# A change to a kernel

A Trainium2 kernel in Tile. Each change is traced through the code before it is run; then its result is given, and at the end why.

## The inputs

From the reference program:

~~~python
D_MODEL = 1024
BATCH = 1
SEQ = 512
DEPTH = 2
CTX_LEN = 256
GRID_W = 64
HEAD_DIM = 64
N_MOD = 9
D_FF = 2816
EPS = 1e-6
NEG_INF = -1e30
NA_HEADS = 4
NA_WIN_H_MAX = 8
NA_WIN_W = 16
NA_QCB = 16
NA_KCB = 32
NA_WIDTH = NA_HEADS * HEAD_DIM
POOL_WINDOWS = (2, 4, 8, 16)
POOL_GROUPS = 4
POOL_WIDTH = 256
POOL_GC = POOL_WIDTH // POOL_GROUPS
GQA_Q_HEADS = 8
GQA_KV_HEADS = 2
GQA_GROUP = GQA_Q_HEADS // GQA_KV_HEADS
GQA_QB = 128
GQA_Q_WIDTH = GQA_Q_HEADS * HEAD_DIM
GQA_KV_WIDTH = GQA_KV_HEADS * HEAD_DIM
ROPE_THETA = 10000.0
OFF_A_Q = 0
OFF_A_K = OFF_A_Q + NA_WIDTH
OFF_A_V = OFF_A_K + NA_WIDTH
OFF_B_U = OFF_A_V + NA_WIDTH
OFF_C_Q = OFF_B_U + POOL_WIDTH
OFF_C_K = OFF_C_Q + GQA_Q_WIDTH
OFF_C_V = OFF_C_K + GQA_KV_WIDTH
D_IN = OFF_C_V + GQA_KV_WIDTH
D_MIX = NA_WIDTH + POOL_WIDTH + GQA_Q_WIDTH
DEPTH_2 = 1
D_ATTN = D_MODEL // 2
N_HEADS = D_ATTN // HEAD_DIM
DILATED_GROUPS = ((128, 1), (512, 4), (2048, 16))
N_GROUPS = len(DILATED_GROUPS)
HYENA_ORDER = 2
def setup_inputs(seed=0):
    out = dict(first_inputs(seed))
    for name, value in second_inputs(seed + 1).items():
        if name != "x":
            out[name + "_2"] = value
    return out
def setup_inputs(seed=0):
    import zlib
    import numpy as np
    out = dict(_drawn_inputs(seed))
    spreads = {}
    factors = {'na_rpb': 8.0,
     'q_norm_g': 8.0,
     'k_norm_g': 8.0,
     'b_ada_2': 22.942,
     'b_in_2': 46.972,
     'conv_b_2': 54.204,
     'filt_freq_2': 5.054,
     'filt_bias_2': 5.985,
     'b_out_2': 8.0,
     'ln_b_2': 5.916}
    for name, (base, spread) in spreads.items():
        noise = np.random.default_rng([zlib.crc32(name.encode()), seed]).standard_normal(out[name].shape)
        drawn = base * np.exp(spread * noise) if base else spread * noise
        out[name] = __import__('jax').numpy.asarray(drawn.astype(out[name].dtype))
    for name, factor in factors.items():
        out[name] = (out[name] * factor).astype(out[name].dtype)
    return out
~~~

## The kernel

This version passes the check below. Parts that the changes do not touch are left out, as marked.

~~~python
import math
from contextlib import ExitStack, nullcontext
from itertools import chain
import numpy as np
import concourse.bass as bass
import concourse.tile as tile
from concourse import mybir
F32 = mybir.dt.float32
F32R = mybir.dt.float32r
I32 = mybir.dt.int32
AF = mybir.ActivationFunctionType
OP = mybir.AluOpType
AX = mybir.AxisListType
PSUM = bass.MemoryType.PSUM
DRAM = bass.MemoryType.DRAM
D = 1024
NX, NCTX = 512, 256
NT = NX + NCTX
KB = 8
# ... lines 20 to 22 left out
EPS = 1e-6
# ... lines 24 to 33 left out
class Net:
# ... lines 35 to 39 left out
        if self._dump is not None and name in self._dump:
            self.nc.sync.dma_start(self._dump[name], ap)
    def setup(self):
        tc, nc, a, es = self.tc, self.nc, self.a, self.es
        self.cp = es.enter_context(tc.tile_pool(name="cp", bufs=1))
# ... lines 45 to 61 left out
        nc.vector.memset(self.eps, EPS)
# ... lines 63 to 65 left out
        for i, n in enumerate(("c", "c_ctx")):
# ... lines 67 to 74 left out
        self.sqacc = cp.tile([128, NT], F32, name="sqacc")
# ... lines 76 to 91 left out
    def ada(self, n):
        nc, a = self.nc, self.a
        if n < 18:
            src, v = a["w_ada"][n // 9][:, (n % 9) * D:(n % 9 + 1) * D], slice(0, 2 if n < 14 else 1)
            boff = VEC["b_ada"] + 8 * n
        else:
            src, v = a["w_ada_2"][0][:, (n - 18) * D:(n - 17) * D], slice(2, 3)
            boff = VEC["b_ada_2"] + 8 * (n - 18)
        src = src.rearrange("(k p) c -> p k c", p=128)
        vs = range(3)[v]
        acc = self.dp and [self.dp.tile([128, 1024], F32, name=f"acc{i}", tag=f"acc{i}", bufs=1) for i in range(len(vs))]
        for k in range(KB):
            raw = self.fp.tile([128, 1024], F32, name="rawf", tag="rawf", bufs=self.nraw)
            nc.sync.dma_start(raw, src[:, k])
            if acc:
                for i, x in enumerate(vs):
                    if k:
                        nc.vector.scalar_tensor_tensor(acc[i], raw, self.cond[:, k, x:x + 1], acc[i], op0=OP.mult, op1=OP.add)
                    else:
                        nc.vector.tensor_scalar(acc[i], raw, self.cond[:, k, x:x + 1], None, op0=OP.mult)
            else:
                if k == 0:
                    ps = self.pd.tile([128, 512], F32, name="pad", tag="ada")
                for g in range(4):
                    nc.tensor.matmul(ps[32 * g:32 * g + 32, :256], self.cond[:, k], raw[:, 256 * g:256 * g + 256],
                                     start=k == 0, stop=k == 7, tile_position=(0, 32 * g))
            if k < 7:
                yield
        if acc:
            ps = self.pd.tile([128, 512], F32, name="pad", tag="ada")
            for i, x in enumerate(vs):
                for g in range(4):
                    nc.tensor.matmul(ps[32 * g:32 * g + 32, :256], self.pick[:, x], acc[i][:, 256 * g:256 * g + 256],
                                     start=i == 0, stop=i == len(vs) - 1, tile_position=(0, 32 * g))
        s = self.t512()[:, :256]
        nc.vector.tensor_copy(s, ps[:, :256])
        pt = self.pa.tile([128, 512], F32, name="padt", tag="aux")
        for b in range(2):
            nc.tensor.transpose(pt[:, 128 * b:128 * b + 128], s[:, 128 * b:128 * b + 128], self.ident)
        m = v.stop - v.start
        for b in range(2):
            nc.vector.tensor_tensor(
                self.mod[:, n, :, :m].rearrange("p (g b) v -> p g b v", b=2)[:, :, b],
                pt[:, 128 * b:128 * b + 128].rearrange("p (g w) -> p g w", g=4)[:, :, v],
                self.vec[:, boff:boff + 8].rearrange("p (g b) -> p g b", b=2)[:, :, b].unsqueeze(2).to_broadcast([128, 4, m]),
                OP.add)
    def ada_now(self, n):
        for _ in self.ada(n):
            pass
# ... lines 141 to 146 left out
    def product(self):
        return self.pm.tile([128, 512], F32, name="mm", tag="mm")
    def fill_chunk(self):
        while self.fillers and self.begun:
            self.fill()
    def fill(self, n=1):
        for _ in range(n):
            if self.fillers:
                self.begun = True
                if next(self.fillers[0], "end") == "end":
                    self.fillers.pop(0)
                    self.begun = False
    def streams(self, ctx=True):
        return (("x", 0, NX), ("c", NX, NCTX)) if ctx else (("x", 0, NX),)
    def t512(self):
        return self.tp.tile([128, 512], F32, name="t512", tag="t512", bufs=2)
    def parts(self, ctx):
        return ((0, 0, NX // 2), (0, NX // 2, NX // 2)) + (((1, NX, NCTX),) if ctx else ())
    def square(self, j, c0, n, eng=None):
        nc = self.nc
        if j == 0:
            nc.scalar.activation(self.sqacc[:, c0:c0 + n], self.h[:, j, c0:c0 + n], AF.Square)
            return
        for c in range(c0, c0 + n, 256):
            cs = slice(c, c + 256)
            sq = self.tp.tile([128, 256], F32, name="sq", tag="sq", bufs=2)
            nc.scalar.activation(sq, self.h[:, j, cs], AF.Square)
            (eng or nc.vector).tensor_tensor(self.sqacc[:, cs], self.sqacc[:, cs], sq, OP.add)
    def rstd_rows(self, src, c0, n, eps):
        nc = self.nc
        nt = n // 128
        ps = self.pa.tile([128, 512], F32, name="pms", tag="aux")
        for t in range(nt):
            nc.tensor.matmul(ps[:, t:t + 1], src[:, c0 + 128 * t:c0 + 128 * t + 128], self.ones[:, :1], start=True, stop=True)
        ms = self.tp.tile([128, 4], F32, name="ms", tag="ms", bufs=2)
        nc.vector.tensor_scalar(ms[:, :nt], ps[:, :nt], 1.0 / D, eps, op0=OP.mult, op1=OP.add)
        r = self.tp.tile([128, 4], F32, name="rs", tag="rs", bufs=2)
        nc.gpsimd.tensor_tensor(r[:, :nt], ms[:, :nt], self.mhalf[:, :nt], OP.pow)
        pb = self.pa.tile([128, 512], F32, name="prs", tag="aux")
        for t in range(nt):
            nc.tensor.transpose(pb[:, 128 * t:128 * t + 128], r[:, t:t + 1].to_broadcast([128, 128]), self.ident)
        return pb
    def open_aT(self, side, n=NT):
        self.aside = side
        self.aes = ExitStack()
        p = self.pool(self.aes, f"aT{self.nc.get_next_instruction_name()}", side=side)
        self.aT = tuple(p.tile([128, KB, n], F32R, name=f"aT{x}") for x in "hl")
        self.wes = ExitStack()
        self.W = self.pool(self.wes, f"W{self.nc.get_next_instruction_name()}", side=side)
# ... lines 196 to 208 stand in the diff
            t = t2[:, 256 * (j % 2):256 * (j % 2) + n]
            nc.vector.scalar_tensor_tensor(t, self.h[:, j, c0:c0 + n], gs[:, j:j + 1], pb[:, :n], op0=OP.mult, op1=OP.mult)
            sh = self.mod[:, ch, j, v:v + 1]
            hi, lo = (x[:, j, c0:c0 + n] for x in self.aT)
            nc.scalar.activation(hi, t, AF.Identity, bias=sh)
            nc.vector.scalar_tensor_tensor(lo, t, sh, hi.bitcast(F32), op0=OP.add, op1=OP.subtract)
    def early(self):
        return self.tc.high_priority(offset=AHEAD)
    def defer(self, fn, depth=2):
        self.late.append(fn)
        while len(self.late) > depth:
            self.late.pop(0)()
    def flush(self):
        while self.late:
            self.late.pop(0)()
    def split(self, hi, lo, src, eng=None):
        self.hi = self.nc.scalar.activation(hi, src, AF.Copy)
        return (eng or self.nc.vector).tensor_tensor(lo, src, hi.bitcast(F32), OP.subtract)
    def mm3(self, ps, w, a, first, last):
        mm = self.nc.tensor.matmul
        mm(ps, w[0], a[0], start=first, stop=False)
        mm(ps, w[0], a[1], start=False, stop=False)
        mm(ps, w[1], a[0], start=False, stop=last)
    def ffn(self, l, i, up, down, ctx, hand_over, beside=None):
        nc, aT = self.nc, self.aT
        ch = 9 * l + 3 * i
        parts = self.parts(ctx)
        whole = ((0, 0, NX), (1, NX, NCTX)) if ctx else ((0, 0, NX),)
        nt = NT if ctx else NX
        splits, nb = (SPLITS, 4) if ctx else (LAST_SPLITS, 5)
        self.nraw = 2
        hg = []
        with ExitStack() as es:
            self.fp = fp = self.pool(es, f"fp{l}{i}")
            down_pool = lambda: self.pool(es, f"dp{l}{i}", side="right" if beside else "left")
            dp = None if beside else down_pool()
            self.dp = dp if ctx else None
            def up_weights(f, pool=None):
                W = [[x.rearrange("p (k c) -> p k c", k=KB) for x in self.weights(up[f][:, 1024 * ab:1024 * ab + 1024], pool, eng=nc.gpsimd if f < 2 and ab else None)]
                     for ab in range(2)]
                return W, (fp.tile([128, nt], F32R, name="uh", tag="uh", bufs=nb), fp.tile([128, nt], F32R, name="ul", tag="ul", bufs=nb))
            def up_part(W, u, part):
                _, c0, n = part
                ps = []
                for ab in range(2):
                    p = self.product()
# ... lines 255 to 258 left out
                s = fp.tile([128, 512], F32, name="sil", tag="sil", bufs=1 if beside else 2)
# ... lines 260 to 262 left out
            def down_weights(f):
                raw = fp.tile([128, D], F32, name="rawf", tag="rawf", bufs=self.nraw)
# ... lines 265 to 268 left out
            def down_part(wd, us, part, fin):
                v, c0, n = part
# ... lines 271 to 274 left out
                for j in range(KB):
                    p = self.product()
# ... lines 277 to 281 left out
                    if fin:
                        self.square(j, c0, n)
            f0, pend = 0, None
            for n in splits[:-1]:
                us, wd = [], []
                for f in range(f0, f0 + n):
                    if f == 0 and not beside:
                        two = [up_weights(g) for g in range(2)]
                        for ps in (parts[:-1], parts[-1:]):
                            for W, u in two:
                                for part in ps:
                                    done, hi = up_part(W, u, part), self.hi
                        us += [u for W, u in two]
                    elif f > 1 or beside:
                        W, u = up_weights(f)
                        for part in (parts if f == 0 else whole):
                            done, hi = up_part(W, u, part), self.hi
# ... lines 299 to 307 left out
                    if f == f0 and pend is not None:
                        for part in whole:
                            down_part(*pend, part, False)
# ... lines 311 to 325 left out
            for part in parts:
                for W, u in Wu:
                    up_part(W, u, part)
                down_part(*pend, part, False)
                down_part(wd, [u for W, u in Wu], part, True)
                hand_over(part)
    def na_bias_scratch(self, l):
# ... lines 333 to 336 left out
        for ty, off in enumerate((0, -8, -16)):
# ... lines 338 to 356 left out
    def rope_tables(self, l):
# ... lines 358 to 361 left out
        for i, n in enumerate(("q_norm_g", "k_norm_g")):
# ... lines 363 to 368 left out
        for i in range(2):
            for s, gg in enumerate((g, gs)):
                nc.vector.tensor_tensor(tab[:, i, :, s], tab[:, i, :, s], gg[:, i].unsqueeze(1).to_broadcast([128, 4, 64]), OP.mult)
        return tab, g
    def head_norm(self, ps, nh, t, which, out):
# ... lines 374 to 380 left out
        nc.vector.tensor_scalar(ss[:, :nh], ss[:, :nh], 1.0 / 64, EPS, op0=OP.mult, op1=OP.add)
# ... lines 382 to 423 left out
    def pv_two(self, P, n, v, st, t, own=0):
# ... lines 425 to 427 left out
        if not odd:
            st["PT"] = [[self.ap.tile([128, 3, 2, 128], F32, name="PT", tag="PT", bufs=4) for _ in range(0, n, step)] for b in range(2)]
        st.setdefault("v", {})[odd] = v
        for b in range(2):
            for g, c0 in enumerate(range(0, n, step)):
# ... lines 433 to 452 left out
    def normalise(self, P, sm, act=False):
# ... lines 454 to 456 left out
        if act:
            nc.scalar.activation(P, P, AF.Copy, scale=r)
        else:
            nc.vector.tensor_scalar(P, P, r, None, op0=OP.mult)
    def soft(self, S, n, act=False):
# ... lines 462 to 464 left out
        nc.vector.tensor_reduce(nm, S, AX.X, OP.max, negate=True)
        P = self.ap.tile([128, 768], F32, name="P", tag="P", bufs=4)[:, :n]
        nc.scalar.activation(P, S, AF.Exp, bias=nm, accum_out=sm)
# ... lines 468 to 475 left out
    def pipeline(self, tasks, depth, beside=iter(()), steps=(), deep=None):
        n = len(tasks)
        ahead = depth
        def fill(m):
            for _ in range(steps[m] if m < len(steps) else 0):
                next(beside, None)
# ... lines 482 to 485 left out
        for m, t in enumerate(tasks):
# ... lines 487 to 495 left out
        for _ in beside:
            pass
    def stack_q(self, dst, a, b, src):
        nc = self.nc
        lo = self.wp.tile(list(src.shape), F32R, name="ql", tag="ql", bufs=2)
        for h, d in ((slice(0, 64), a), (slice(64, 128), b)):
            nc.scalar.activation(dst(d, h), src[h], AF.Copy)
            nc.vector.tensor_tensor(lo[h], src[h], dst(d, h).bitcast(F32), OP.subtract)
        nc.gpsimd.dma_start(dst(a, slice(64, 128)), lo[0:64])
        self.stacked = nc.gpsimd.dma_start(dst(b, slice(0, 64)), lo[64:128])
    def scores(self, S, q, ks, kl):
        for c, k in ks:
            n = k.stop - k.start
            for i, x in enumerate(kl):
                self.nc.tensor.matmul(S[:, c:c + n], q, x[:, k], start=i == 0, stop=i == 1)
    def mix(self, l, qctx, hand_over):
        nc, tc, a = self.nc, self.tc, self.a
        ch = 9 * l
        mm = nc.tensor.matmul
        aT, near = self.aT, self.aside
        far = "left" if near == "right" else "right"
        with ExitStack() as es, ExitStack() as fs, ExitStack() as rs:
# ... lines 518 to 528 left out
            with ExitStack() as ws:
                self.wp = self.pool(ws, f"wp{l}", side=near)
                unit = lambda i: self.unit(a["w_in"][l, i])
                def tok_major(W, tiles, ev):
                    for t in tiles:
                        p = self.product()
# ... lines 535 to 537 left out
                def feat_major(i, st, ev):
                    W = unit(i)
                    for b in range(2):
                        for nm, c0, n in st:
                            p = self.product()
# ... lines 543 to 546 left out
                def ev_kv(t, p):
# ... lines 548 to 550 left out
                    ts = slice(128 * t, 128 * t + 128)
                    def ev(pt):
                        for b in range(2):
                            h = slice(64 * b, 64 * b + 64)
# ... lines 555 to 568 left out
                def ev_qa(b, p, nm, c0, n):
                    if nm == "x":
                        nc.scalar.activation(qaT[:, b, :NX].rearrange("p (j r c) -> p r j c", j=4, c=16),
                                             p.rearrange("p (r j c) -> p r j c", j=4, c=16), AF.Copy, scale=0.125)
                    else:
                        nc.scalar.activation(qaT[:, b, NX:], p, AF.Copy, scale=0.125)
# ... lines 575 to 607 left out
            with ExitStack() as ats:
# ... lines 609 to 623 left out
                for j, c0 in enumerate((0, 8, 24, 32)):
# ... lines 625 to 645 left out
            parts = self.parts(qctx)
            def out_block(W, j, part, fin):
                v, c0, n = part
                p = self.product()
                for m, k in enumerate((4, 5, 6, 7, 2, 3, 0, 1)):
# ... lines 651 to 653 left out
                self.square(j, c0, n)
            late = []
            for j in range(KB):
                W = [x.rearrange("p (k c) -> p k c", k=KB) for x in self.weights(a["w_out"][l, j // 2][:, 1024 * (j % 2):1024 * (j % 2) + 1024])]
                if j < 5:
                    for part in (((0, 0, NX), (1, NX, NCTX)) if qctx else ((0, 0, NX),)):
                        out_block(W, j, part, False)
                else:
                    late.append(W)
            for part in parts:
                for j, W in enumerate(late):
                    out_block(W, 5 + j, part, True)
                hand_over(part)
# ... lines 667 to 672 left out
    def gqa_tasks(self, QS, KS, vc, oT, perm):
        tasks = []
        for i in range(4):
            st = {}
            for t in range(4):
                d = {}
                ts = slice(128 * t, 128 * t + 128)
                def scores(i=i, ts=ts, d=d):
                    d["S"] = []
                    for b in range(2):
                        S = self.ps.tile([128, 1024], F32, name="S", tag="s")
                        self.scores(S, QS[:, 2 * i + b, ts], [(0, slice(0, 512)), (512, slice(512, NT))], (KS[:, b], KS[:, 2 + b]))
# ... lines 685 to 695 left out
    def ctx_tasks(self, QS, KS, vc, qaT, kaT, va, oT):
        mm = self.nc.tensor.matmul
        tasks = []
        for i in range(6):
            st = {}
            for t in range(2):
                d = {}
                ts = slice(NX + 128 * t, NX + 128 * t + 128)
                def scores(i=i, ts=ts, d=d):
                    S = self.ps.tile([128, 1024], F32, name="S", tag="s")
                    for b in range(2):
                        r = slice(64 * b, 64 * b + 64)
                        if i < 4:
                            self.scores(S, QS[:, 2 * i + b, ts], [(512 * b, slice(NX, NT))], (KS[:, b], KS[:, 2 + b]))
                        else:
                            mm(S[:, 512 * b:512 * b + NCTX], qaT[r, i - 4, ts], kaT[r, i - 4, NX:], start=True, stop=True)
# ... lines 712 to 726 left out
    def na_tasks(self, qaT, kaT, va, vj, nab, oT, perm):
        nc = self.nc
        mm = nc.tensor.matmul
        tasks = []
        for p in range(2):
            st = {}
            for j in range(4):
# ... lines 734 to 736 left out
                def scores(j=j, p=p, c0=c0, d=d):
                    S = d["S"] = self.ps.tile([128, 1024], F32, name="S", tag="s")
                    rr = [slice(64 * b, 64 * b + 64) for b in range(2)]
                    for b, r in enumerate(rr):
                        k = kaT[r, p, :NX].rearrange("d (r c) -> d r c", c=64)[:, :, c0:c0 + 32]
                        mm(S[:, 512 * b:512 * b + 256].rearrange("q (y c) -> q y c", c=32), qaT[r, p, 128 * j:128 * j + 128], k,
                           start=True, stop=True)
                    for b, r in enumerate(rr):
                        mm(S[:, 512 * b + 256:512 * b + 512], qaT[r, p, 128 * j:128 * j + 128], kaT[r, p, NX:], start=True, stop=True)
                def soft(p=p, ty=ty, d=d):
                    S = d["S"]
                    d["P"] = []
                    for b in range(2):
# ... lines 750 to 756 left out
                        nc.scalar.activation(P, P, AF.Exp, bias=nm, scale=-1.0, accum_out=sm)
# ... lines 758 to 772 left out
    def pool_windows(self, U, qctx):
        nc, a = self.nc, self.a
        T = nc.gpsimd.tensor_tensor
        lo, hi = slice(0, 64), slice(64, 128)
        for _, c0, n in self.streams(qctx):
            o = c0 and 528
            e = n + 8
            for b in range(2):
                u = U[:, b, o:o + n + 16]
                w = self.ap.tile([128, NX + 16], F32, name="pw2", tag="pw2", bufs=1)
                s4 = self.sqacc[:, :NX + 16]
                T(w[:, 1:e + 8], u[:, 0:e + 7], u[:, 1:e + 8], OP.add)
                T(s4[:, 2:e + 7], w[:, 1:e + 6], w[:, 3:e + 8], OP.add)
                if b:
                    T(w[:, 4:e + 5], s4[:, 2:e + 3], s4[:, 6:e + 7], OP.add)
                    T(s4[hi, 8:e], w[hi, 4:e - 4], w[hi, 12:e + 4], OP.add)
                nc.gpsimd.tensor_copy(s4[lo, 8:e], w[lo, 8:e])
                rc = self.ap.tile([128, NX + 16], F32, name="rc", tag="pw2", bufs=1)
                nc.gpsimd.dma_start(rc[:, 8:e], a["pool_rc"][:, b, o + 8:o + e])
                T(s4[:, 8:e], s4[:, 8:e], rc[:, 8:e], OP.mult)
                T(u[:, 8:e], s4[:, 8:e], u[:, 8:e], OP.subtract)
    def pool_mix(self, l, U, oT, qctx, ap):
        nc, a = self.nc, self.a
        bd = ap.tile([128, 2, 128], F32, name="bd")
        nc.gpsimd.dma_start(bd, a["pool_bd"][l])
        for b in range(2):
            p = self.ps.tile([128, 1024], F32, name="pw", tag="s")
            o = VEC["pool_scale"] + 2 * l + b
            for s, (nm, c0, n) in enumerate(self.streams(qctx)):
                u0 = (8, 536)[s]
                nc.tensor.matmul(p[:, c0:c0 + n], bd[:, b], U[:, b, u0:u0 + n], start=True, stop=True)
                y = ap.tile([128, 512], F32, name="py", tag="py", bufs=2)
                nc.scalar.activation(y[:, :n], p[:, c0:c0 + n], AF.Identity, scale=self.vec[:, o:o + 1])
                d = [self.places(x[:, 2 + b, c0:c0 + n], not qctx) for x in oT]
                self.split(*d, y[:, :n] if qctx else y.rearrange("d (i r) -> d i r", r=4))
    def pool(self, es, name, bufs=1, **kw):
        return es.enter_context(self.tc.tile_pool(name=name, bufs=bufs, reuse_waits="tile", **kw))
    def split_tables(self):
        for n in range(4):
            raw = self.fp.tile([128, 1024], F32, name="rawf", tag="rawf", bufs=self.nraw)
            self.nc.sync.dma_start(raw, self.a["dft"][n // 2][:, 1024 * (n % 2):1024 * (n % 2) + 1024])
            tab = [self.dp.tile([128, 1024], F32R, name=f"tab{x}", tag=f"acc{x}", bufs=1) for x in range(2)]
            self.split(*tab, raw)
            for x in range(2):
                self.nc.gpsimd.dma_start(self.dft[n // 2, x, n % 2], tab[x])
            yield
    def dft_tables(self, pool, which):
        t = [pool.tile([128, 2, 1024], F32R, name=f"dt{x}", tag=f"dt{x}") for x in "hl"]
        for cs in range(2):
            for x in range(2):
                self.nc.gpsimd.dma_start(t[x][:, cs], self.dft[which, x, cs])
        return t
    def dft_forward(self, ps, tab, z, cs, par, kb):
        o = 128 * kb
        for n, r in enumerate((par, par + 2)):
# ... lines 828 to 835 stand in the diff
        for c in TWO_PI:
            nc.vector.scalar_tensor_tensor(x, k, -c, x, op0=OP.mult, op1=OP.add)
        nc.vector.tensor_scalar(x, x, PI_LO, -PI_LO, op0=OP.min, op1=OP.max)
        nc.scalar.activation(out, x, AF.Sin)
    def filters(self):
        nc, a = self.nc, self.a
        mm = nc.tensor.matmul
        self.dft = self.dr.tile([2, 2, 2, 128, 1024], F32R, name="dft")
        self.H = self.dr.tile([2, 2, 128, 4, 512], F32, name="Hs")
        self.H256 = self.dr.tile([2, 2, 512], F32, name="Hs256")
        with ExitStack() as es:
            fp = self.pool(es, "flt", side="right")
# ... lines 848 to 866 stand in the diff
            yield
            for cs in range(2):
                tab = [fp.tile([128, 4, 256], F32R, name=f"ft{x}", tag=f"ft{x}") for x in "hl"]
                raw = self.raw()
                load(raw, a["dft"][0][:, 1024 * cs:1024 * cs + 1024])
                with self.tc.issue_after(chain.ins):
                    self.split(*tab, raw.rearrange("p (r k) -> p r k", r=4), nc.gpsimd)
                for hf in range(2):
                    c = slice(256 * hf, 256 * hf + 256)
                    dec = fp.tile([128, 4, 256], F32, name="dec", tag="dec", bufs=2)
                    load(dec, a["decay"][:, :, c])
                    for o in range(2):
                        w4 = self.raw()[:, :256]
                        load(w4, a["filt_w4"][:, o, c])
                        if cs:
                            nc.vector.tensor_scalar(w4[64:128], w4[64:128], -1.0, None, op0=OP.mult)
                        w4s = [fp.tile([128, 256], F32R, name=f"w4{x}", tag=f"w4{x}") for x in "hl"]
                        self.split(*w4s, w4)
                        z = [fp.tile([128, 4, 256], F32R, name=f"z{x}", tag=f"z{x}") for x in "hl"]
                        for par in range(2):
                            p = self.product()
                            for i in range(2):
                                r = par + 2 * i
                                self.mm3(p[:, 256 * i:256 * i + 256], [x[:, 128 * r:128 * r + 128] for x in h4], w4s, True, True)
                            t = self.t512().rearrange("p (i c) -> p i c", i=2)
                            nc.vector.tensor_tensor(t, p.rearrange("p (i c) -> p i c", i=2), dec[:, par::2], OP.mult)
                            if par == 0 and cs == 0:
                                fbias = fp.tile([1, 256], F32, name="fbias", tag="fbias")
                                load(fbias, a["filt_bias"][:, o, c])
                                nc.vector.tensor_tensor(t[0:1, 0], t[0:1, 0], fbias, OP.add)
                                d = self.t512()
                                nc.vector.tensor_tensor(d[:, :256], t[:, 0], t[:, 1], OP.subtract)
                                pn = self.pa.tile([128, 512], F32, name="fn", tag="aux")
                                mm(pn[0:1, :256], self.ones[:, :1], d[:, :256], start=True, stop=True)
                                h256 = fp.tile([1, 256], F32, name="h256", tag="h256")
                                nc.scalar.activation(h256, pn[0:1, :256], AF.Copy, scale=1.0 / 512)
                                nc.gpsimd.dma_start(self.H256[o:o + 1, 0, c], h256)
                            self.split(z[0][:, par::2], z[1][:, par::2], t)
                        yield
                        for kb in range(2):
                            p = self.product()
                            for par in range(2):
                                for n, r in enumerate((par, par + 2)):
                                    self.mm3(p[:, 256 * par:256 * par + 256], [t[:, r, 128 * kb:128 * kb + 128] for t in tab],
                                             [x[:, r] for x in z], n == 0, n == 1)
                            H = fp.tile([128, 2, 256], F32, name="Hf", tag="Hf", bufs=2)
                            od = fp.tile([128, 256], F32, name="od", tag="od")
                            nc.scalar.activation(od, p[:, 256:], AF.Copy, scale=1.0 / 512)
# ... lines 915 to 926 left out
    def b2_block(self, W, evs, cols=slice(0, NX)):
        n = cols.stop - cols.start
        for b in range(2):
            p = self.product()
            for k in range(KB):
                self.mm3(p[:, :n], [w[:, 128 * b:128 * b + 128] for w in W[k]], [x[:, k, cols] for x in self.h2], k == 0, k == KB - 1)
# ... lines 933 to 938 left out
    def block2_norm(self, part):
        nc, h = self.nc, self.h
        _, c0, n = part
        cs, nt = slice(c0, c0 + n), n // 128
# ... lines 943 to 968 left out
        ps = self.pa.tile([128, 512], F32, name="pms", tag="aux")
        for t in range(nt):
            nc.tensor.matmul(ps[:, t:t + 1], self.sqacc[:, c0 + 128 * t:c0 + 128 * t + 128], self.ones[:, :1], start=True, stop=True)
# ... lines 972 to 974 left out
        nc.vector.tensor_scalar(ms[:, :nt], ps[:, :nt], 1.0 / D, EPS, op0=OP.mult, op1=OP.add)
# ... lines 976 to 978 left out
        ps = self.pa.tile([128, 512], F32, name="pms", tag="aux")
# ... lines 980 to 987 left out
        pb = self.pa.tile([128, 512], F32, name="prs", tag="aux")
        for t in range(nt):
            nc.tensor.transpose(pb[:, 128 * t:128 * t + 128], q[:, nt + t:nt + t + 1].to_broadcast([128, 128]), self.ident)
        gs = T("gs2", KB)
        nc.vector.tensor_scalar(gs, self.mod[:, 19, :, 0], 1.0, None, op0=OP.add)
        for j in range(KB):
# ... lines 994 to 998 left out
            nc.vector.scalar_tensor_tensor(t, h[:, j, cs], gs[:, j:j + 1], pb[:, :n], op0=OP.mult, op1=OP.mult)
            nc.scalar.activation(hi, t, AF.Identity, bias=sh)
            nc.vector.scalar_tensor_tensor(lo, t, sh, hi.bitcast(F32), op0=OP.add, op1=OP.subtract)
    def residual(self):
# ... lines 1003 to 1011 left out
        for t in range(4):
            for hf in range(2):
                xt = self.t512()
                self.transpose_to(lambda c: self.h[:, 4 * hf + c, 128 * t:128 * t + 128], 4,
                                  lambda pt: nc.scalar.activation(xt, pt, AF.Identity, bias=ra[:, 1, t:t + 1],
                                                                  scale=ra[:, 0, t:t + 1]))
                nc.vector.tensor_tensor(xt, xt, rows[:, 512 * hf:512 * hf + 512], OP.add)
                nc.gpsimd.dma_start(self.x2s[t, :, 512 * hf:512 * hf + 512], xt)
    def rows_of(self, rows, cols):
        for o in range(0, cols.shape[1], 4):
            self.transpose_to(lambda c: cols[:, o + c:o + c + 1].to_broadcast([128, 128]), 4,
# ... lines 1023 to 1046 left out
    def b2_attn(self):
        nc, tc, a = self.nc, self.tc, self.a
        mm = nc.tensor.matmul
        with ExitStack() as es, ExitStack() as rs:
# ... lines 1051 to 1058 left out
            def value(W, bv, t, s):
                p = self.product()
# ... lines 1061 to 1065 left out
            for x in range(2):
                cols = slice(NX // 2 * x, NX // 2 * x + NX // 2)
                for u in range(2):
                    self.b2_block(W[u], [lambda p, b=2 * u + bb: nc.scalar.activation(sg[:, b, cols], p, AF.Silu, bias=self.bias2(36 + b))
                                         for bb in range(2)], cols)
# ... lines 1071 to 1091 left out
            def queries(p_):
# ... lines 1093 to 1095 left out
                for g in range(3):
                    W = self.b2_units(5 + 9 * (p_ // 2) + 3 * (p_ % 2) + g)
                    for b in range(2):
                        p = self.product()
# ... lines 1100 to 1103 left out
                        else:
                            nc.scalar.activation(qT[:, g], p, AF.Identity, bias=bq[:, g, p_:p_ + 1], scale=scq[:, p_:p_ + 1])
                        yield
            def run(*work):
                for _ in chain(*work):
                    pass
            stage = self.stage_weights(bp)
            def staging(work):
                for k, x in enumerate(work):
                    if k % 2 == 0:
                        next(stage, None)
# ... lines 1115 to 1117 left out
            for s in range(2):
                for pp in range(2):
# ... lines 1120 to 1123 left out
                    if p_ == 0:
# ... lines 1125 to 1128 left out
                        self.product = lambda: self.pa.tile([128, 512], F32, name="pw", tag="aux")
                    st = {}
                    tasks = []
                    for r in range(4):
                        d = {}
                        ts = slice(128 * r, 128 * r + 128)
                        def scores(ts=ts, d=d, qT=qT, kT=kT):
                            S = d["S"] = sps.tile([128, 2, 1024], F32, name="S", tag="s")
                            for c, g, k in ((0, 0, slice(0, 512)), (512, 1, ts), (640, 2, ts)):
                                for b in range(2):
                                    rw = slice(64 * b, 64 * b + 64)
                                    mm(S[:, b, c:c + k.stop - k.start], qT[rw, g, ts], kT[rw, g, k], start=True, stop=True)
                        def soft(r=r, d=d, p_=p_):
                            d["P"] = []
                            for b in range(2):
# ... lines 1144 to 1146 left out
                                nc.vector.tensor_tensor_reduce(P, d["S"][:, b, :768], dist[:, r], -2.0 ** -(2 * p_ + b + 1), 3e38,
                                                               OP.add, OP.min, nm)
                                nc.scalar.activation(P, P, AF.Exp, bias=nm, scale=-1.0, accum_out=sm)
                                self.normalise(P, sm)
                                d["P"].append(P)
                        def prod(r=r, ts=ts, d=d, v=vals[s], pp=pp, st=st):
                            def val(b, c):
                                cs = slice(128 * pp + 64 * b, 128 * pp + 64 * b + 64)
# ... lines 1155 to 1170 left out
    def b2_rattn(self, sr):
        room = [self.ap.tile([128, 3, 512], F32, name="sr", tag=f"{x}T", bufs=2) for x in "qk"]
        room = [x[:, i] for x in room for i in range(2)]
        for u in range(4):
            W = self.b2_units(28 + u)
            for b in range(2):
                p = self.product()
# ... lines 1178 to 1183 left out
    def b2_merge_attn(self, sr):
        nc, a = self.nc, self.a
        self.m1 = self.dr.tile([KB, 128, 512], F32, name="m1")
        for q in range(2):
            P = self.proj(0, q)
            for b in range(4):
                j = 4 * q + b
                p = self.product()
# ... lines 1192 to 1265 left out
    def long_conv(self, es, z, x1, x2, hp):
        nc = self.nc
        yT = z
        if True:
# ... lines 1270 to 1272 left out
            for o in range(2):
# ... lines 1274 to 1277 left out
                for kb in range(2):
# ... lines 1279 to 1283 left out
                    for cs in range(2):
# ... lines 1285 to 1292 left out
                        if kb == 0 and cs == 1:
                            rows = self.sqacc[0:1, :512], T("e1")[0:1]
# ... lines 1295 to 1304 left out
                    for c0, c1 in (((0, 256), (256, 512)) if o and kb else ((0, 512),)):
                        cc = (slice(None), slice(None), slice(c0, c1))
# ... lines 1307 to 1313 left out
                        for n, (i, op) in enumerate(((0, OP.add), (0, OP.subtract), (1, OP.subtract), (1, OP.add))):
# ... lines 1315 to 1349 left out
    def b2_out(self):
        nc, tc, a = self.nc, self.tc, self.a
        with ExitStack() as es:
# ... lines 1353 to 1366 left out
            with ExitStack() as ws:
                self.wp = self.pool(ws, "b2ow", side="right")
                for q in range(2):
                    for b in range(4):
                        j = 4 * q + b
                        t = self.wp.tile([128, 2, 512], F32, name="mi", tag="mi", bufs=4)
                        for i, x in enumerate((self.sh, self.m1)):
                            last = nc.sync.dma_start(t[:, i], x[j])
                        p = self.product()
# ... lines 1376 to 1393 left out
            for r in range(4):
                for hf in range(2):
                    p = self.product()
# ... lines 1397 to 1399 left out
                    sl = slice(512 * hf, 512 * hf + 512)
                    with self.early() if r == 3 else nullcontext():
                        nc.vector.tensor_tensor(xs[:, r, sl], xs[:, r, sl], p, OP.add)
                        if hf == 0:
                            st = self.wp.tile([128, 2, 6], F32, name="st", tag="st", bufs=2)
                        nc.vector.bn_stats(st[:, hf], xs[:, r, sl])
                mv = self.wp.tile([128, 2], F32, name="mv", tag="mv", bufs=2)
                nc.vector.bn_aggr(mv, st)
                sc = self.wp.tile([128, 1], F32, name="sc", tag="sc", bufs=2)
                nc.vector.tensor_scalar(sc, mv[:, 1:2], 1e-5, None, op0=OP.add)
                nc.gpsimd.tensor_tensor(sc, sc, self.mhalf[:, 0:1], OP.pow)
                for hf in range(2):
                    sl = slice(512 * hf, 512 * hf + 512)
                    o = self.wp.tile([128, 512], F32, name="fo", tag="fo", bufs=4)
                    nc.vector.scalar_tensor_tensor(o, xs[:, r, sl], mv[:, 0:1], lg[:, sl], op0=OP.subtract, op1=OP.mult)
                    nc.vector.scalar_tensor_tensor(o, o, sc, lb[:, sl], op0=OP.mult, op1=OP.add)
                    nc.sync.dma_start(a["out"][0].rearrange("(i r) d -> r i d", r=4)[r][:, sl], o)
        self.aes.close()
    def block2(self):
        self.h2 = self.aT
        for n, o in zip("hl", self.h2):
            self.dump(f"h2{n}", o.bitcast(F32))
        with ExitStack() as self.hes:
            with ExitStack() as self.yes:
                self.b2_attn()
            hp = self.pool(self.hes, "b2z")
            self.yh = [hp.tile([128, 4, 512], F32R, name=f"yh{x}") for x in "hl"]
            self.b2_hyena()
            for n, o in zip("hl", self.yh):
                self.dump(f"yh{n}", o.bitcast(F32))
            self.b2_out()
    def run(self):
        tc, nc, a = self.tc, self.nc, self.a
        with self.es:
            self.setup()
            self.tp = self.es.enter_context(tc.tile_pool(name="tp", bufs=2))
            self.mhalf = self.cp.tile([128, 4], F32, name="mhalf")
            nc.vector.memset(self.mhalf, -0.5)
            self.na_mask = self.cp.tile([128, 3, 32], F32, name="na_mask")
            nc.gpsimd.dma_start(self.na_mask, a["na_mask"])
            self.na_t, self.flip = {}, 0
            self.open_psum()
            es = self.es
            es.callback(lambda: self.ges.close())
            self.open_aT("left")
            with ExitStack() as st:
                self.fp = self.pool(st, "fp0")
                spectra = self.filters()
                next(spectra)
# ... lines 1449 to 1464 stand in the diff
                for _ in range(99 if last else 8):
                    next(spectra, None)
                if last:
                    with tc.issue_after(self.spectra_out.ins):
                        self.na_bias_scratch(0)
                        self.na_bias_scratch(1)
            self.fillers = [self.ada(n) for n in range(2, 21)] + [self.split_tables()]
            self.dump("mod", self.mod[:, :2])
            nothing = lambda part: None
            for l in range(2):
                qctx = l == 0
                last = 3 * l
                self.ffn(l, 0, a["ffn1_up"][l], a["ffn1_down"][l], True,
                         nothing if self.upto <= last + 1 else lambda part: self.norm_mod(l, 1, part), None if l else beside)
                self.dump(f"h1{l}", self.h)
                if self.upto <= last + 1:
                    return self.stop()
                self.mix(l, qctx, nothing if self.upto <= last + 2 else lambda part: self.norm_mod(l, 2, part))
                self.dump(f"h2{l}", self.h)
                if self.upto <= last + 2:
                    return self.stop()
                if l == 1:
                    self.WX = self.pool(self.wxs, "wx", side="right")
                self.ffn(l, 2, a["ffn2_up"][l], a["ffn2_down"][l], qctx,
                         nothing if self.upto <= last + 3 else self.block2_norm if l else lambda part: self.norm_mod(1, 0, part))
                self.dump(f"h3{l}", self.h)
                if self.upto <= last + 3:
                    return self.stop()
            self.block2()
    def stop(self):
        self.fill_chunk()
        self.close_aT()
def arrays_of(i):
    c = np.ascontiguousarray
    A = {}
    def cols(v):
        return np.reshape(v, (-1, 128)).T
    A["hT"] = c(np.concatenate([i["x"][0], i["ctx"][0]], axis=0).T.reshape(KB, 128, NT).transpose(1, 0, 2))
    A["vecs"] = c(np.concatenate([cols(i[n]) for n in VEC], axis=1))
    for n in ("w_ada", "w_ada_2"):
        A[n] = c(i[n])
    for n in ("ffn1_up", "ffn2_up"):
        A[n] = c(i[n].reshape(2, KB, 128, 2, FB, 128).transpose(0, 4, 2, 3, 1, 5)).reshape(2, FB, 128, 2048)
    for n in ("ffn1_down", "ffn2_down"):
        A[n] = c(i[n])
    qh = np.concatenate([1024 + 64 * h + np.arange(64) for h in QORD])
    cols_in = np.concatenate([np.arange(0, 512), np.arange(768, 1024), np.arange(512, 768), qh, np.arange(1536, 1792)])
# ... lines 1512 to 1528 left out
    order += list(range(40, 52)) + list(range(52, 56))
    order += list(range(56, 72))
# ... lines 1531 to 1538 left out
    A["filt_w1"] = c(i["filt_w1_2"][0])
    A["filt_w2"] = c(i["filt_w2_2"][0])
    A["filt_w3"] = c(np.concatenate([i["filt_w3_2"][0]] * 2, axis=1))
    A["filt_b"] = c(np.concatenate([np.stack([i[n][0] for n in ("filt_b1_2", "filt_b2_2", "filt_b3_2", "filt_freq_2")], axis=1)] * 2))
# ... lines 1543 to 1547 left out
def constants():
# ... lines 1549 to 1554 left out
    S = np.concatenate([s * np.sin(x) for x, s in ((ang[0], -1), (ang[0], 1), (ang[1], -1), (ang[1], 1))], axis=1)
    K["rope"] = np.stack([C, S], axis=1).reshape(4, 128, 2, 64).transpose(1, 0, 2, 3).astype(f).copy()
    m = np.zeros((3, 16, 32), f)
    for ty, j in enumerate((0, 1, 3)):
        col = 16 * j + np.arange(16)[:, None]
        kc = (0, 8, 24, 32)[j] + np.arange(32)[None]
        c0 = np.clip(col - 8, 0, 48)
# ... lines 1562 to 1564 left out
    for g, w in enumerate((2, 4, 8, 16)):
# ... lines 1566 to 1584 left out
    C, S = np.cos(th), np.sin(th)
    S[:, 0] = np.where(tok % 2 == 0, np.cos(np.pi * tok / 2), np.sin(np.pi * tok / 2))
    C, S = C.astype(f), np.where(np.abs(S) < 1e-12, 0, S).astype(f)
# ... lines 1588 to 1595 left out
    K["posT"] = pos[tok].T.copy()
# ... lines 1597 to 1606 left out
def kernel(**inputs):
# ... lines 1608 to 1611 left out
    a = {n: nc.dram_tensor("in_" + n, v.shape, F32, kind="ExternalInput").ap() for n, v in arrays.items()}
# ... lines 1613 to 1617 left out
~~~

## The check

Each version is built for the chip and then run in the instruction-level simulator with its race detector on. The run must end, and the outputs must be finite and agree with the reference within bounds. A version can fail by a data race, a semaphore race, a deadlock, NaN or inf, wrong values, a read of memory that it has not written, or a refusal by the build. The simulator fills memory that was never written with NaN and refuses most reads of bytes that still belong to an earlier tile. Tile gives a tile its slot at its first write; tiles of one tag take their slots in the order in which the code first writes them, while other ready work may be reordered; a deadlock over slots is found when the kernel is built. The race detector takes semaphore waits and drains, with what follows from them, as order. Queue order serves between TensorE's matmuls and transposes, except in the row-tile case below; on another engine it does not order a compute instruction's write after an earlier compute instruction's read, whatever the distance. It also counts as data races, when nothing orders them, two engines on one PSUM bank and 32-partition quadrant, reads included; two matmuls from different row tiles of one tiling mode into one bank and quadrant; and two Pool instructions in which different Q7 cores both read or both write the same 16 partitions, the cores being counted from each operand's start partition. A wait on an engine's compute instruction covers its earlier compute instructions. Most reads of SBUF or PSUM bytes last written under another tensor's name are refused, padding included.

## Change 1, to the kernel above

~~~diff
--- before.py
+++ after.py
@@ -196,13 +196,13 @@
     def close_aT(self):
         self.wes.close()
         self.aes.close()
-    def norm_mod(self, l, i, part):
+    def norm_mod(self, l, i, part, pb=None):
         nc, ch = self.nc, 9 * l + 3 * i
         v, c0, n = part
         gs = self.tp.tile([128, KB], F32, name="gs", tag="gs", bufs=3)
         g = VEC["norm_g"] + (3 * l + i) * 8
         nc.vector.scalar_tensor_tensor(gs, self.mod[:, ch + 1, :, v], 1.0, self.vec[:, g:g + 8], op0=OP.add, op1=OP.mult)
-        pb = self.rstd_rows(self.sqacc, c0, n, EPS)
+        pb = pb or self.rstd_rows(self.sqacc, c0, n, EPS)
         for j in range(KB):
             if j % 2 == 0:
                 t2 = self.t512()
@@ -828,8 +828,7 @@
             self.mm3(ps, [t[:, cs, 256 * r + o:256 * r + o + 128] for t in tab], [x[:, r] for x in z], n == 0, n == 1)
     def sine(self, out, ps, b, f, pool):
         nc = self.nc
-        n = ps.shape[0]
-        x, k = (pool.tile([128, 512], F32, name="sx", tag="Hf", bufs=2)[:n] for _ in range(2))
+        x, k = (pool.tile([128, 512], F32, name="sx", tag="Hf", bufs=2)[:, :ps.shape[1]] for _ in range(2))
         nc.vector.tensor_scalar(x, ps, b, f, op0=OP.add, op1=OP.mult)
         nc.vector.tensor_scalar(k, x, INV2PI, MAGIC, op0=OP.mult, op1=OP.add)
         nc.vector.tensor_scalar(k, k, MAGIC, None, op0=OP.subtract)
@@ -848,19 +847,25 @@
             load = nc.sync.dma_start
             posT = fp.tile([33, 512], F32, name="posT", tag="zh")
             w1 = fp.tile([33, 64], F32, name="w1")
-            w2 = fp.tile([64, 64], F32, name="w2")
-            w3 = fp.tile([64, 128], F32, name="w3")
+            w2 = fp.tile([128, 64], F32, name="w2")
+            w3 = fp.tile([128, 128], F32, name="w3")
             fb = fp.tile([128, 4], F32, name="fb")
-            for t, n in ((posT, "posT"), (w1, "filt_w1"), (fb, "filt_b"), (w2, "filt_w2"), (w3, "filt_w3")):
+            half = [slice(64 * i, 64 * i + 64) for i in range(2)]
+            cols = [slice(256 * i, 256 * i + 256) for i in range(2)]
+            for t, n in ((posT, "posT"), (w1, "filt_w1"), (fb, "filt_b"), (w2[half[0]], "filt_w2"), (w2[half[1]], "filt_w2"),
+                         (w3[half[0]], "filt_w3"), (w3[half[1]], "filt_w3")):
                 load(t, a[n])
-            hcur = posT
-            for n, w in enumerate((w1, w2, w3)):
-                p = self.product()[:64 if n < 2 else 128]
-                m = p.shape[0]
-                mm(p, w, hcur, start=True, stop=True)
-                hn = fp.tile([m, 512], F32, name="fh", tag=("zl", "zh", "zl")[n])
-                self.sine(hn, p, fb[:m, n:n + 1], fb[:m, 3:4], fp)
-                hcur = hn
+            p = self.product()[:, :256]
+            for i in range(2):
+                mm(p[half[i]], w1, posT[:, cols[i]], start=True, stop=True)
+            for n in range(2):
+                hcur = fp.tile([128, 256], F32, name="fh", tag=("zl", "zh")[n])
+                self.sine(hcur, p, fb[:, n:n + 1], fb[:, 3:4], fp)
+                p = self.product() if n else self.product()[:, :256]
+                for i in range(2):
+                    mm(p[:, cols[i]] if n else p[half[i]], (w3 if n else w2)[half[i]], hcur[half[i]], start=True, stop=True)
+            hcur = fp.tile([128, 512], F32, name="fh", tag="zl")
+            self.sine(hcur, p, fb[:, 2:3], fb[:, 3:4], fp)
             nc.vector.memset(hcur[64:128, 0:1], 0.0)
             h4 = [fp.tile([128, 512], F32R, name=f"h4{x}") for x in "hl"]
             chain = self.split(*h4, hcur)
@@ -1449,16 +1454,24 @@
                 self.ada_now(0)
                 for j in range(0, KB, 2):
                     nc.sync.dma_start(self.h[:, j:j + 2, :NX], a["hT"][:, j:j + 2, :NX])
-                for _ in range(1):
-                    next(spectra)
-                self.ada_now(1)
+                next(spectra)
+                scale = self.ada(1)
+                for _ in range(6):
+                    next(scale)
+                parts = self.parts(True)
+                def squares(part):
+                    for j in range(KB):
+                        self.square(j, *part[1:], nc.gpsimd if part[1] >= 256 else None)
+                squares(parts[0])
+                pb = self.rstd_rows(self.sqacc, *parts[0][1:], EPS)
+                for _ in scale:
+                    pass
                 for j in range(0, KB, 4):
                     nc.sync.dma_start(self.h[:, j:j + 4, NX:], a["hT"][:, j:j + 4, NX:])
-                for _, c0, n in self.parts(True):
-                    for j in range(KB):
-                        self.square(j, c0, n, nc.gpsimd if c0 >= 256 else None)
-                for part in self.parts(True):
-                    self.norm_mod(0, 0, part)
+                for part in parts[1:]:
+                    squares(part)
+                for part in parts:
+                    self.norm_mod(0, 0, part, None if part[1] else pb)
                 for _ in range(2):
                     next(spectra)
             def beside(last):
~~~

### Trace

**Step 1. The hunks.**
- Hunk 1, `norm_mod`: optional `pb`; `pb or self.rstd_rows(...)`. Touches pool `pa`, tag `aux`.
- Hunk 2, `sine`: `x`, `k` (tag `Hf`, bufs 2) are sliced on the free axis, `[:, :ps.shape[1]]`, instead of the partition axis.
- Hunk 3, `filters`: `w2` becomes [128,64] and `w3` [128,128], each half loaded by its own DMA. Layers 1 and 2 run on [128,256], with two token halves stacked on partitions. Each layer issues two matmuls into one `product()` tile (tag `mm`). Tags `zl`, `zh` are reused.
- Hunk 4, `run`: `ada(1)` is advanced six steps, then come the squares of part 0 and an early `rstd_rows`, then the rest of `ada(1)`. `pb` is held until `norm_mod(0, 0, parts[0], pb)`.

**Step 2. Loads and shapes of hunk 3.**
- `filt_w2` is [64,64] and goes into `w2[0:64]` and `w2[64:128]`.
- `filt_w3` is concatenated twice on axis 1, so [64,128], and goes into `w3[0:64]` and `w3[64:128]`. All 128 partitions of both tiles are written under their own names before any matmul reads them.
- `filt_b` is four columns stacked and then doubled on axis 0, so [128,4]. Rows 64..127 repeat rows 0..63, which is what `fb[:, n:n + 1]` on 128 partitions needs.
- Growth per partition is nil, because the row widths stay 256 B and 512 B.

**Step 3. Layer 1.** `mm(p[half[i]], w1, posT[:, cols[i]], start=True, stop=True)`.
- i=0: operands start at partition 0 with K=33; output is partitions 0..63, columns 0..255.
- i=1: same start partition; output is partitions 64..127, columns 0..255, from `posT` columns 256..511.
- Both come from row tile 0 and write quadrants {0,1} and {2,3}. Does the second `start` disturb the first result? The Trainium skill, "PSUM — Partial Sum Buffer", states that a first matmul clears only written-bits, in the quadrants it writes, and leaves the data. Neither matmul accumulates, so both halves stand.

**Step 4. Layer 2, n=0.**
- `hcur` is [128,256], tag `zl`. `sine` reads `p` [128,256], all of it written in step 3, and `x`, `k` are [128,256] to match.
- The next `p` is `product()[:, :256]`. i=0: `w2[0:64]`, `hcur[0:64]`, output partitions 0..63. i=1: `w2[64:128]`, `hcur[64:128]`, output partitions 64..127.
- The operands start at 0 and at 64, so these are different row tiles into one bank. Is that the counted conflict? The quadrants are {0,1} against {2,3}, and the check requires a shared bank and quadrant. Disjoint quadrants close it.

**Step 5. Layer 3, n=1.**
- `hcur` is [128,256], tag `zh`, written by `sine` from the layer-2 product. `p = self.product()` is one [128,512] fp32 tile: 512 × 4 B = 2 KiB per partition, exactly one bank.
- i=0: `mm(p[:, 0:256], w3[0:64], hcur[0:64])`. K=64 from partition 0, M=128, output partitions 0..127, quadrants 0 to 3.
- i=1: `mm(p[:, 256:512], w3[64:128], hcur[64:128])`. K=64 from partition 64, M=128, again quadrants 0 to 3 of the same bank.
- The Trainium skill, "TensorE: Matmul & The Clock Gate", ties the row tile to the start partition of the operands, so these are row tiles 0 and 64 of one 64×128 tiling.
- Does anything order the two? They are adjacent on TensorE. Both wait on the same `Sin` activation that writes `hcur` and on the `w3` loads, and neither reads what the other writes. Tile gives two TensorE instructions queue order only, and the check does not accept queue order across row tiles.
- Do disjoint columns help? The Trainium skill, "PSUM — Partial Sum Buffer", says different row tiles cannot access one bank at the same time, and that a different address in the same bank and quadrant still collides.
- The printed passing code keeps row tiles apart by bank: `S[:, 512 * b:512 * b + 256]` with `rr[b]` in `na_tasks`, and `S[:, b, ...]` in `b2_attn`. The replaced code used a single matmul here.
- Finding: two matmuls from different row tiles write one bank and quadrant with no wait between them, on every schedule.

**Step 6. Values and tags of hunk 3.**
- Token order: columns 0..255 come from the half holding `posT` columns 0..255, and columns 256..511 from the other half. This equals the old [128,512] layout that `memset(hcur[64:128, 0:1], 0.0)` expects.
- Tag `zh`: `posT` is last read by the layer-1 matmuls, before the n=1 `hcur` is first written.
- Tag `zl`: the n=0 `hcur` is last read by the layer-2 matmuls, before the final `hcur` is written. One slot per tag suffices, with no cycle.
- Tag `Hf`: each `sine` takes two tiles and ends its use of them at the activation.

**Step 7. `ada(1)` split.**
- The loop yields after k=0..6, so six `next` calls trace k=0..5. `for _ in scale` traces k=6, k=7 and the tail.
- The accumulation sits in `pad`, tag `ada`, pool `pd`. The matmuls of `rstd_rows` go to `pms`, a different live tile and hence a different bank, so their `start=True` leaves the group's bits alone.
- `squares(parts[0])` reads `h[:, j, 0:256]`, loaded by the four DMAs just above, and writes `sqacc[:, 0:256]` before `rstd_rows` reads it.
- The engine choice matches the old one: `part[1]` is 0, 256, 512.

**Step 8. Lifetime of `pb` on tag `aux`.**
- First writes in order: `pms` (part 0), `prs` (`pb`), `padt` of `ada(1)`, then `pms` of part 1.
- `pb` is read by `norm_mod`, which needs `gs` from `self.mod[:, 1]`, and that is written from `padt`. So `padt` needs a slot while `pb` is live.
- With two slots, `pms` is freed after the `tensor_scalar` into `ms`, and `padt` takes that slot. With one slot, `padt` would wait for `pb`, which waits for `padt`.
- The slot count of `pa` is in lines that are left out, so nothing is concluded from it.
- `None if part[1] else pb` hands `pb` only to the part with c0=0, whose `pb[:, :256]` was written by two transposes. How `pb or ...` evaluates a tile is builder behaviour on which the Trainium skill does not say anything.

**Step 9. Forecast.** The layer-3 pair of step 5 is certain on every schedule, and it lies in the first segment of `filters`, early in the run. The slot cycle of step 8 would surface at build and so come earlier, but it needs a single `aux` slot, which the printed lines do not show. Steps 2 to 4, 6 and 7 close. The expected first failure is a PSUM bank conflict between the two `w3` matmuls.

Verdict before the run: it fails with a data race (chance of passing: 7 in 100).

### Result

The version failed with a data race.

~~~text
PsumBankConflict: PSUM bank conflict (core 0): PE WRITE(mm_166) and the earlier PE WRITE(mm_166) both use PSUM bank 4, partitions 0-31, and nothing orders them: the earlier instruction is PE instruction #21 and engine PE is only synchronized with PE instructions through #8. PSUM collision: two Tensor Engine matmuls from different row tiles (stationary operands at SBUF partitions 0 and 64, tiling mode 64x128) write the same PSUM bank quadrant (partitions 0-127 and 0-127) without ordering. The PE array runs different row tiles of one tiling mode concurrently; on trn2 this is NRT error 1004 (PSUM_COLLISION) at 4 or more fp32 columns per matmul and silently wrong sums at 1-2 columns.
Prior Instruction I-167 :  PE Matmult wait:S[Activation_49]>=4 out=[dt.float32@mm_166_set:[[512, 128], [1, 256]]] in=[dt.float32@fh_155_set:[[256, 64], [1, 256]], dt.float32@w3_129_set:[[128, 64], [1, 128]]] start_tensor_calc=True stop_tensor_calc=True tile_size=(64, 128) tile_position=(0, 0)  update:S[PE_49]++1
Current Instruction I-168 :  PE Matmult wait:S[DMAHW7_49]>=16 out=[dt.float32@mm_166_set+256:[[512, 128], [1, 256]]] in=[dt.float32@fh_155_set+16384:[[256, 64], [1, 256]], dt.float32@w3_129_set+8192:[[128, 64], [1, 128]]] start_tensor_calc=True stop_tensor_calc=True tile_size=(64, 128) tile_position=(64, 0)  update:S[PE_49]++1
~~~

## Trying a fix

Step 5 found this: I-167 and I-168 are the two `w3` matmuls, at tile positions (0, 0) and (64, 0), writing columns 0 and 256 of `mm_166`. Each needs its own PSUM tile. Step 4's disjoint-quadrant pair can stay.

~~~diff
--- before.py
+++ after.py
@@ -862,9 +862,13 @@
                 hcur = fp.tile([128, 256], F32, name="fh", tag=("zl", "zh")[n])
                 self.sine(hcur, p, fb[:, n:n + 1], fb[:, 3:4], fp)
-                p = self.product() if n else self.product()[:, :256]
-                for i in range(2):
-                    mm(p[:, cols[i]] if n else p[half[i]], (w3 if n else w2)[half[i]], hcur[half[i]], start=True, stop=True)
-            hcur = fp.tile([128, 512], F32, name="fh", tag="zl")
-            self.sine(hcur, p, fb[:, 2:3], fb[:, 3:4], fp)
+                if n == 0:
+                    p = self.product()[:, :256]
+                    for i in range(2):
+                        mm(p[half[i]], w2[half[i]], hcur[half[i]], start=True, stop=True)
+            hid, hcur = hcur, fp.tile([128, 512], F32, name="fh", tag="zl")
+            for i in range(2):
+                p = self.product()[:, :256]
+                mm(p, w3[half[i]], hid[half[i]], start=True, stop=True)
+                self.sine(hcur[:, cols[i]], p, fb[:, 2:3], fb[:, 3:4], fp)
             nc.vector.memset(hcur[64:128, 0:1], 0.0)
             h4 = [fp.tile([128, 512], F32R, name=f"h4{x}") for x in "hl"]
~~~

Each `w3` matmul now has its own product tile. Two live tiles use different banks, and a reused slot waits for the first `sine`, so neither case leaves an unordered pair. Each `sine` reads only its own product tile, so there is no slot cycle even with one `mm` slot. Tags `zl`, `zh` and `Hf` keep their sizes. The remaining risk is a later fault, perhaps in the early `rstd_rows`, that the first failure hid; the build has already accepted its slots. Chance of passing: 88 in 100.

The patched version passed the check.

The run confirms the patch, though it was not run on a chip. It cures the fault: each `w3` matmul writes its own product tile, and no wait between the two matmuls is added beyond slot reuse. The stacked halves, both `w3` loads and the early `rstd_rows` stay. It gives up only the single 512-column last `sine`, now two calls of 256 columns. "Each needs its own PSUM tile" is too strict, because a real wait between the two matmuls would also give the missing order. No other printed place needs mending.

## Why change 1 failed

The rule stands in the message: unordered matmuls from different row tiles of one tiling mode may not use one bank and quadrant at once, even at disjoint columns. Before the change each layer was a single matmul, so no pair existed.

A chip would be harmed: at 256 fp32 columns per matmul, above the threshold, the run ends in an error status (not run on a chip).

The trace in hindsight. The forecast was right, and step 5 decided it. One detail there is loose: "Both wait on the same `Sin` activation" and on the `w3` loads; as emitted, I-167 carries only the `Activation_49` wait and I-168 only the `DMAHW7_49` wait. Step 8 rested on the left-out slot count of `pa` and on how `pb or` evaluates; the failing version was built and the patched version keeps those lines and passes, so neither does harm in the check. The runs show neither the slot count nor how `pb or` evaluates, since a tile that counts as false would only make `norm_mod` call `rstd_rows` again. The patched version also keeps the layer-2 pair of step 4, which the check accepts.

To carry over. When a matmul is split so that its operands start at different partitions, list the bank and output quadrants of each piece. Pieces from different row tiles of one tiling mode that share both need separate banks or quadrants, or a real wait or an explicit drain between them, even at disjoint columns.
